# A change to a kernel

A Trainium2 kernel in raw Bass. Each change is traced through the code before it is run; then its result is given, and at the end why.

## The inputs

From the reference program:

~~~python
D_MODEL = 1024
BATCH = 1
SEQ = 512
DEPTH = 1
GRID_W = 64
MLA_HEADS = 8
MLA_NOPE = 64
MLA_ROPE = 32
MLA_V = 64
MLA_QK = MLA_NOPE + MLA_ROPE
Q_LORA = 256
KV_LORA = 128
MLA_WIDTH = MLA_HEADS * MLA_V
ROPE_THETA = 10000.0
Q_BLOCK = 128
NA_HEADS = 8
NA_DH = 64
NA_WIDTH = NA_HEADS * NA_DH
NA_KR_MAX = 8
NA_KC = 16
MIX_WIDTH = MLA_WIDTH + NA_WIDTH
OFF_CQ = 0
OFF_CKV = OFF_CQ + Q_LORA
OFF_KPE = OFF_CKV + KV_LORA
OFF_NA = OFF_KPE + MLA_ROPE
IN_COLS = OFF_NA + 3 * NA_WIDTH
N_GROUPS = 4
EXPERTS_PER_GROUP = 4
N_EXPERTS = N_GROUPS * EXPERTS_PER_GROUP
TOP_K_IN_GROUP = 2
D_EXPERT = 256
EPS = 1e-6
kernel_name = 'hybrid_mla_natten_hiermoe_encoder'
_drawn_inputs = setup_inputs
def setup_inputs(seed: int = 0) -> dict:
    key = jax.random.key(seed)
    ks = jax.random.split(key, 24)
    L, D = DEPTH, D_MODEL
    f32 = jnp.float32
    def nrm(k, shape, scale):
        return jax.random.normal(k, shape, f32) * scale
    def gain(k, shape):
        return 1.0 + 0.05 * jax.random.normal(k, shape, f32)
    return {
        'x': jax.random.normal(ks[0], (BATCH, SEQ, D), f32),
        'g_mix_norm': gain(ks[1], (L, D)),
        'w_in': nrm(ks[2], (L, D, IN_COLS), D ** -0.5),
        'g_q_a': gain(ks[3], (L, Q_LORA)),
        'w_q_b': nrm(ks[4], (L, Q_LORA, MLA_HEADS * MLA_QK), Q_LORA ** -0.5),
        'g_kv_a': gain(ks[5], (L, KV_LORA)),
        'w_kv_b': nrm(ks[6], (L, KV_LORA, MLA_HEADS * (MLA_NOPE + MLA_V)), KV_LORA ** -0.5),
        'g_mla_q': gain(ks[7], (L, MLA_QK)),
        'g_mla_k': gain(ks[8], (L, MLA_QK)),
        'g_na_q': gain(ks[9], (L, NA_DH)),
        'g_na_k': gain(ks[10], (L, NA_DH)),
        'na_rpb': nrm(ks[11], (L, NA_HEADS, 2 * NA_KR_MAX - 1, 2 * NA_KC - 1), 0.1),
        'g_mla_out': gain(ks[12], (L, MLA_WIDTH)),
        'g_na_out': gain(ks[13], (L, NA_WIDTH)),
        'w_out': nrm(ks[14], (L, MIX_WIDTH, D), MIX_WIDTH ** -0.5),
        'g_ffn_norm': gain(ks[15], (L, D)),
        'w_router_group': nrm(ks[16], (L, D, N_GROUPS), D ** -0.5),
        'b_router_group': nrm(ks[17], (L, N_GROUPS), 0.01),
        'w_router_expert': nrm(ks[18], (L, D, N_EXPERTS), D ** -0.5),
        'b_router_expert': nrm(ks[19], (L, N_EXPERTS), 0.01),
        'w_gate': nrm(ks[20], (L, N_EXPERTS, D, D_EXPERT), D ** -0.5),
        'w_up': nrm(ks[21], (L, N_EXPERTS, D, D_EXPERT), D ** -0.5),
        'w_down': nrm(ks[22], (L, N_EXPERTS, D_EXPERT, D), D_EXPERT ** -0.5),
    }
def setup_inputs(seed=0):
    import zlib
    import numpy as np
    out = dict(_drawn_inputs(seed))
    spreads = {}
    factors = {'b_router_group': 16.044, 'b_router_expert': 8.0}
    for name, (base, spread) in spreads.items():
        noise = np.random.default_rng([zlib.crc32(name.encode()), seed]).standard_normal(out[name].shape)
        drawn = base * np.exp(spread * noise) if base else spread * noise
        out[name] = __import__('jax').numpy.asarray(drawn.astype(out[name].dtype))
    for name, factor in factors.items():
        out[name] = (out[name] * factor).astype(out[name].dtype)
    return out
~~~

## The kernel

This version passes the check below. Parts that the changes do not touch are left out, as marked.

~~~python
import math
import numpy as np
import concourse.bass as bass
from concourse import mybir
from contextlib import ExitStack
P = 128
SEQ, D_MODEL = 512, 1024
T = SEQ // P
KD = D_MODEL // P
GRID_W = 64
ROWS = SEQ // GRID_W
TCOLS = GRID_W // T
ROPE_BASE = 10000.0
H = 8
NOPE, ROPE, DV = 64, 32, 64
QK = NOPE + ROPE
# ... lines 17 to 19 left out
NAW = H * DH
# ... lines 21 to 28 left out
G, EPG = 4, 4
E = G * EPG
F = 256
EPS = 1e-6
NEG = -1.0e30
C_MIX, C_LAT, C_OUT, C_FFN = 0, 8, 11, 19
C_QG, C_KG, C_NQ, C_NK = 27, 28, 29, 30
NCOL = 31
R_QPE, R_KPE, R_INVN, R_INVQ, R_BIAS = 0, 32, 64, 67, 70
NROW = R_BIAS + G + E
TOP = 2
CAP, BLK = 96, 32
ITEMS = E * CAP // P
EXTRA = TOP * SEQ // (CAP + 1)
FAR = 1 << 20
RING = 5
K_TRI, K_ONE, K_E, K_BASE, K_I = 0, P, 2 * P, 2 * P + E, 2 * P + 2 * E
K_GRP = K_I + EXTRA
# ... lines 47 to 53 stand in the diff
R_TOK, R_W0, R_W1, R_E0 = range(D_MODEL, ROW)
def build(nc, x, cols_d, rows_d, rope_d, rpb_d, consts_d, w_in_lat, w_in_k, w_in_q, w_in_v, w_qb, w_kvb, w_out, w_r,
          w_gu_d, w_dn_d, out):
    fp32 = mybir.dt.float32
# ... lines 58 to 60 left out
    AX = mybir.AxisListType
    ctx = ExitStack()
    with ctx:
        def sem(name):
            return ctx.enter_context(nc.semaphore(name))
        KB = 256
        arena = ctx.enter_context(nc.sbuf_tensor("arena", [P, 204 * KB], fp32))
        small = ctx.enter_context(nc.sbuf_tensor("small", [P, 980], fp32))
        def at(kb, *shape, parts=P):
            n = math.prod(shape)
            a = arena[0:parts, int(kb * KB):int(kb * KB) + n]
            if len(shape) == 2:
                return a.rearrange("p (a b) -> p a b", a=shape[0])
            if len(shape) == 3:
                return a.rearrange("p (a b c) -> p a b c", a=shape[0], b=shape[1])
            return a
        rope_cos, rope_sin = at(146.5, T, ROPE), at(203.5, T, ROPE)
        x_sb = at(0, T, D_MODEL)
# ... lines 79 to 96 left out
        naq = at(147, T, NAW)
        nak = at(155, T, NAW)
# ... lines 99 to 109 left out
        mixTB = at(144, 4, P)
        mixTL = at(110, 4, P)
        osq = [at(116, 4, P), at(142, 4, P)]
# ... lines 113 to 119 stand in the diff
        w_dn = [at(kb, 2, D_MODEL) for kb in (80, 171, 195, 179, 187)]
        xg = [at(154.9375 + 4.015625 * i, ROW) for i in range(3)]
        xT = [at(147, KD, P), at(167, KD, P)]
        sil = [at(140, F), at(141, F)]
# ... lines 124 to 127 left out
        sels = at(109, T, 64)
# ... lines 129 to 133 left out
        ident = at(203, P)
        pos = [0]
        def sm(*shape):
            n = math.prod(shape)
            a = small[:, pos[0]:pos[0] + n]
            pos[0] += n
            if len(shape) == 2:
                a = a.rearrange("p (a b) -> p a b", a=shape[0])
            if len(shape) == 3:
                a = a.rearrange("p (a b c) -> p a b c", a=shape[0], b=shape[1])
            return a
        cols = sm(NCOL)
# ... lines 146 to 157 left out
        kpe_tmp = sm(ROPE)
        logits = sm(T, E)
        slots = [sm(T, TOP).bitcast(i32) for _ in range(2)]
        slot_f = sm(3, T, TOP)
        most = sm(1)
        most_i = sm(1).bitcast(i32)
# ... lines 164 to 169 stand in the diff
        ms_x1 = sm(T)
        rs_x1 = sm(T)
        ms_o = sm(2, T)
        rs_o = sm(2, T)
        bank = [ctx.enter_context(nc.psum_tensor(f"bank{i}", [P, 512], fp32)) for i in range(8)]
        TPB = [bank[0], bank[1]]
        MMB = bank[2:6]
        SB = [bank[2], bank[3]]
# ... lines 178 to 184 stand in the diff
        s_x = [sem(f"x_in{t}") for t in range(T)]
        s_win = [sem(f"w_in_in{g}") for g in range(4)]
        s_wlat = sem("w_lat_first_half_in")
# ... lines 188 to 190 left out
        s_sqx, s_tp = sem("x_squared"), sem("transposed")
        s_tpe = [sem("bank0_read_by_dve"), sem("bank1_read_by_dve")]
        s_tpa = [sem("bank0_read_by_act"), sem("bank1_read_by_act")]
# ... lines 194 to 200 left out
        s_mx, s_ex = sem("max_ready"), sem("exps_ready")
# ... lines 202 to 207 left out
        s_x1sq, s_h2s, s_lg, s_lgr = sem("x1_squared"), sem("h2_ready"), sem("logits_ready"), sem("logits_read")
        s_var, s_sqrt, s_root = sem("variance_ready"), sem("deviation_ready"), sem("root_ready")
        s_nakr = sem("nak_scales_ready")
        s_k, s_zeros, s_zero = sem("constants_in"), sem("zeros_ready"), sem("slots_zeroed")
        s_pick, s_exps, s_sel = sem("tops_ready"), sem("top_exps_ready"), sem("choice_ready")
# ... lines 213 to 219 stand in the diff
        s_tt, s_te = sem("expert_transposed"), sem("expert_transposes_read")
        s_gu, s_sil, s_hid = sem("gate_up_ready"), sem("silu_ready"), sem("hidden_ready")
        s_dn, s_ya, s_yv = sem("down_ready"), sem("y_left_copied"), sem("y_right_copied")
# ... lines 223 to 225 left out
        MU = T * H
# ... lines 227 to 232 left out
        order = [("x", t, b) for t in range(T) for b in range(2)]
        order += [("lat", t, 0) for t in range(T)]
        order += [(w, t, b) for t in range(T) for w in ("k", "q") for b in range(2)]
        for s in range(PAIRS):
            order += [("p", *divmod(2 * s, H))] + ([SIDE_A[s]] if s in SIDE_A else [])
            order += [("p", *divmod(2 * s + 1, H))] + ([SIDE_B[s]] if s in SIDE_B else [])
# ... lines 239 to 247 stand in the diff
                u = (MU if kind == "nap" else 0) + t * H + h
                return s_PT[u % 2], u // 2 + 1
            act = kind in BY_ACT
            same = [k[0] not in ("nap", "p") and (k[0] in BY_ACT) == act for k in order[p % 2:p + 1:2]]
            return (s_tpa if act else s_tpe)[p % 2], sum(same)
# ... lines 253 to 269 left out
        group = {key: n for n, key in enumerate(groups)}
        ROUTER_AT = {9: 0, 12: 1}
        LOGITS_AT = {9: 0, 13: 1, 15: 2}
        RANKS_AT = {10: 0, 14: 1}
        LAST_Q = PAIRS - H // 2
# ... lines 275 to 288 stand in the diff
            eng.wait_ge(s_most, 1)
            tiles = eng.value_load(most_i[0:1, 0:1], min_val=0, max_val=EXTRA)
            with ExitStack() as more:
                for i in range(1, EXTRA):
# ... lines 293 to 309 left out
        def _(sp):
            sp.dma_start(x_sb[:, 0, :], x[0]).then_inc(s_x[0], 16)
# ... lines 312 to 336 left out
            def load_dn(n, e):
                sp.dma_start(w_dn[n % RING], row(w_dn_d, e)).then_inc(s_wdn[n % RING], 16)
            def row(w, e):
                return (w[e:e + 1] if isinstance(e, int) else w[bass.ds(e, 1)]).rearrange("o q p f -> p (o q) f")
            def expert(n):
                if n < E:
                    return n
                sp.wait_ge(s_extra, 1)
                return sp.value_load(x_expert[0:1, n - E:n - E + 1], min_val=0, max_val=E - 1)
            sp.wait_ge(s_tp, turn["q", T - 1, 1] + 1)
            load_wo(0)
            sp.dma_start(w_r_sb, w_r).then_inc(s_wr, 16)
            sp.dma_start(konst, consts_d).then_inc(s_k, 16)
            load_dn(0, 0)
            sp.wait_ge(s_mm, NAV + T)
            load_wo(1)
            load_gu(0, 0)
            sp.wait_ge(s_S, MU)
            load_gu(1, 1)
            for half in range(2):
                sp.wait_ge(s_pv[half], MU // 2)
            load_dn(1, 1)
            sp.wait_ge(s_y, group["a", T - 1, 1] + 1)
            load_gu(3, 3)
            sp.wait_ge(s_S, 2 * MU)
            load_dn(3, 3)
# ... lines 363 to 368 stand in the diff
            sp.wait_ge(s_y, len(groups))
            load_gu(4, 4)
            for t in range(T):
                sp.wait_ge(s_x1, group["b", t, 1] + 1)
                sp.dma_start(out[t], x_sb[:, t, :]).then_inc(s_out, 16)
            for g in range(LAST):
                for n in range(RING, E + 1):
                    if last_item(n - RING) == g:
                        sp.wait_ge(s_gu, g + 1)
                        load_gu(n, expert(n))
                for n in range(RING, E + 1):
                    if last_item(n - RING) == g - 1:
                        sp.wait_ge(s_dn, 2 * g)
                        load_dn(n, expert(n))
            def extra_sp(g):
                n = E + g - ITEMS
                sp.wait_ge(s_dn, 2 * g)
# ... lines 386 to 388 left out
                sp.wait_ge(s_tt, turn_x(g - 3, 1) + 1)
                sp.wait_ge(s_tag, g - 2)
                sp.dma_start(xg[g % 3], x_dram[g * P:(g + 1) * P, :]).then_inc(s_xg[g % 3], 16)
            passes(sp, extra_sp)
            sp.wait_ge(s_out, 16 * T)
# ... lines 394 to 396 left out
        def _(pool):
            n = [0]
            def link(ins):
                n[0] += 1
                ins.then_inc(c_pool, 1)
                pool.wait_ge(c_pool, n[0])
# ... lines 403 to 460 left out
            for w, (name, buf) in enumerate((("nak", nak), ("naq", naq))):
                if w:
                    pool.wait_ge(s_root, root["naq", 0] + 1)
                else:
                    pool.wait_ge(s_nakr, 1)
                for t in range(T):
                    v = buf[:, t, :].rearrange("p (h d) -> p h d", h=H)
                    nc.gpsimd.tensor_tensor(v, v, rs_na[:, w, t, :].unsqueeze(2).to_broadcast([P, H, DH]),
                                            ALU.mult).then_inc(s_nan, 1)
            def out_root(half, t):
                pool.wait_ge(*bank_read(turn["ms", half, t]))
# ... lines 472 to 475 left out
            def send(t, k, at_slot, rows, done):
                nc.gpsimd.indirect_dma_start(
                    out=x_dram,
                    out_offset=bass.IndirectOffsetOnAxis(ap=at_slot[:, t, k:k + 1], axis=0),
                    in_=h2s[t], in_offset=None,
                    bounds_check=rows * P - 1, oob_is_err=False).then_inc(done, 16)
            def dispatch(t):
                pool.wait_ge(s_zero, 16)
                pool.wait_ge(s_h2s, t + 1)
# ... lines 485 to 491 stand in the diff
            x1_root(0)
            out_root(1, 1)
            dispatch(0)
# ... lines 495 to 507 left out
            def add(g):
# ... lines 509 to 511 left out
                nc.gpsimd.indirect_dma_start(
                    out=out_rows, out_offset=bass.IndirectOffsetOnAxis(ap=tag_row[:, g, 0:1], axis=0),
                    in_=y_sb[g % 3], in_offset=None,
                    bounds_check=SEQ - 1, oob_is_err=False, compute_op=ALU.add).then_inc(s_add[g % 3], 16)
# ... lines 516 to 533 left out
        def _(act):
# ... lines 535 to 539 left out
            def link(ins):
                n[0] += 1
                ins.then_inc(c_act, 1)
                act.wait_ge(c_act, n[0])
# ... lines 544 to 547 left out
            def projection(name, t, dst, width):
# ... lines 549 to 551 left out
                nc.scalar.activation(dst[:, t, :], product_bank(i)[:, 0:width], ACT.Copy,
                                     scale=rs_x[:, t:t + 1]).then_inc(s_mme, 1)
# ... lines 554 to 571 left out
            def turned(name, t):
                dst, col = (kT, C_KG) if name == "k" else (qT, C_QG)
                for b in range(2):
                    p = turn[name, t, b]
                    act.wait_ge(s_tp, p + 1)
                    nc.scalar.activation(dst[:, 4 * b:4 * b + 4, t * P:(t + 1) * P],
                                         TPB[p % 2][0:QK, :].rearrange("p (a b) -> p a b", a=4), ACT.Copy,
                                         scale=cols[0:QK, col:col + 1]).then_inc(s_tpa[p % 2], 1)
            def na_turned(name, t):
                dst, col = (nakT, C_NK) if name == "nak" else (naqT, C_NQ)
                p = turn[name, t, 0]
                act.wait_ge(s_tp, p + 1)
                nc.scalar.activation(dst[:, :, t * P:(t + 1) * P],
                                     TPB[p % 2][:, :].rearrange("p (a b) -> p a b", a=4), ACT.Copy,
                                     scale=cols[:, col:col + 1]).then_inc(s_tpa[p % 2], 1)
            def scaled(u, probs):
                t, h = divmod(u % MU, H)
                act.wait_ge(s_rs, u + 1)
                nc.scalar.activation(probs, probs, ACT.Copy,
                                     scale=rsum[:, t % 2, u // MU, h:h + 1]).then_inc(s_ps, 1)
            def out_squares(half, t):
                act.wait_ge(s_oe, half * T + t + 1)
                act.wait_ge(s_osum, half * T + t)
                nc.scalar.activation(osq[half], OB[t % 2][:, :].rearrange("p (a b) -> p a b", a=4), ACT.Square,
                                     scale=NAW ** -0.5).then_inc(s_osq, 1)
            def last_squares(pair):
                for parity in range(2):
                    act.wait_ge(s_pv[parity], PAIRS + LAST_Q + pair + 1)
                act.wait_ge(s_osum, 2 * T - 1)
                nc.scalar.activation(osq[1][:, pair, :], OB[1][:, pair * P:(pair + 1) * P], ACT.Square,
# ... lines 602 to 608 stand in the diff
                act.wait_ge(s_root, root["x1", t] + 1)
                nc.scalar.activation(h2s[t][:, 0:D_MODEL], x_sb[:, t, :], ACT.Copy, scale=rs_x1[:, t:t + 1]).then_inc(s_h2s, 1)
            def top_exps(t):
                act.wait_ge(s_pick, t + 1)
# ... lines 613 to 698 left out
                    h2_rows((9, 12, 15).index(e))
            last_squares(2)
            last_squares(3)
# ... lines 702 to 718 stand in the diff
                    act.wait_ge(s_hid, g - 1)
                nc.scalar.activation(sil[g % 2], GU[g % 2][:, 0:F], ACT.Silu).then_inc(s_sil, 1)
            def left_y(g):
# ... lines 722 to 725 left out
                nc.scalar.activation(y_sb[g % 3][:, 0:512], YR[g % 2][0][:, :], ACT.Copy,
                                     scale=tag_sb[:, g, 0:1]).then_inc(s_ya, 1)
            for g in range(LAST + 1):
                silu(g)
                if g + 4 <= LAST:
                    if g + 4 == LAST:
                        act.wait_ge(s_over, 16 * TOP * T)
# ... lines 733 to 741 left out
        def _(dve):
            n = [0]
            def link(ins):
                n[0] += 1
                ins.then_inc(c_dve, 1)
                dve.wait_ge(c_dve, n[0])
# ... lines 748 to 761 left out
            for t in range(T):
                dve.wait_ge(s_sqr, t + 1)
                for j, (a, b) in enumerate(((0, Q_LORA), (Q_LORA, Q_LORA + KV_LORA), (Q_LORA + KV_LORA, LAT))):
                    last = nc.vector.tensor_reduce(ms_lat[:, t, j:j + 1], sq[t % 2][:, a:b], AX.X, ALU.add)
# ... lines 766 to 851 left out
            def side_turn(key):
                kind, t, b = key
                if kind == "ms":
                    p = turn[key]
                    dve.wait_ge(s_tp, p + 1)
                    nc.vector.tensor_copy(ms_o[:, t, b:b + 1], TPB[p % 2][:, 0:1]).then_inc(s_tpe[p % 2], 1)
                if kind == "h2":
                    with_gain(h2T[t % 2][:, 4 * b:4 * b + 4, :], key, 4, C_FFN + 4 * b)
            def add_projected(key):
                kind, t, b = key
# ... lines 862 to 867 left out
            def logits_out(t):
# ... lines 869 to 876 left out
                nc.vector.scalar_tensor_tensor(logits[:, t, :], RB[t][:, G:G + E], rs_x1[:, t:t + 1],
                                               rows[:, R_BIAS + G:R_BIAS + G + E], ALU.mult, ALU.add).then_inc(s_lgr, 1)
                dve.wait_ge(s_lgr, t + 1)
# ... lines 880 to 887 left out
                nc.vector.tensor_scalar(r[:, 75:76], em[:, 0:1], -1.0, None, ALU.mult).then_inc(s_pick, 1)
                link(nc.vector.tensor_copy(ef, ei[:, 0:2].bitcast(u32)))
                nc.vector.tensor_scalar(r[:, 80:96], konst[:, K_E:K_E + E], ef[:, 0:1], None, ALU.is_equal)
                link(nc.vector.tensor_scalar(r[:, 96:112], konst[:, K_E:K_E + E], ef[:, 1:2], None, ALU.is_equal))
                nc.vector.tensor_tensor(sels[:, t, 0:E], r[:, 80:96], r[:, 96:112], ALU.add).then_inc(s_sel, 1)
            def chosen(t, k):
                return route[:, t, 80 + E * k:80 + E * (k + 1)]
# ... lines 895 to 904 stand in the diff
                                                        accum_out=slot_f[:, 0, t, k:k + 1]))
                nc.vector.tensor_copy(slots[0][:, t, :], slot_f[:, 0, t, :]).then_inc(s_slot, 1)
            def weights_out(t):
# ... lines 908 to 914 left out
                nc.vector.tensor_copy(h2s[t][:, R_TOK:R_TOK + 1], konst[:, K_ROW + t:K_ROW + t + 1]).then_inc(s_wts, 1)
# ... lines 916 to 921 left out
            def score_max(u):
# ... lines 923 to 925 left out
                nc.vector.tensor_reduce(nmax[:, u % 2, u % H:u % H + 1], SB[u % 2][:, :], AX.X, ALU.max,
                                        negate=True).then_inc(s_mx, 1)
# ... lines 928 to 951 left out
            def biased(n):
                t, h = divmod(n, H)
                lo, hi = WIN[t]
                kind = 0 if t == 0 else 2 if t == T - 1 else 1
# ... lines 956 to 999 left out
            side_turn(("h2", T - 1, 1))
            weights_out(2)
            ranks_out(2)
            logits_out(T - 1)
            weights_out(T - 1)
# ... lines 1005 to 1011 stand in the diff
                    link(nc.vector.scalar_tensor_tensor(x_tmp, counts, float(bound), x_tmp, ALU.is_gt, ALU.add))
                a, b = x_start, x_end
                link(nc.vector.tensor_copy(a, x_tmp))
# ... lines 1015 to 1026 left out
            def slots_out():
                link(nc.vector.scalar_tensor_tensor(x_adj, x_start, float(P), konst[:, K_BASE:K_BASE + E],
                                                    ALU.mult, ALU.subtract))
                link(nc.vector.tensor_scalar(x_adj, x_adj, float(ITEMS * P - CAP), 1.0 / FAR, ALU.add, ALU.mult))
                over, slot = sels[:, :, 3 * E:4 * E], sels[:, :, 2 * E:3 * E]
                link(nc.vector.tensor_tensor(over, over, x_adj.unsqueeze(1).to_broadcast([P, T, E]), ALU.mult))
                link(nc.vector.tensor_tensor(slot, slot, over, ALU.add))
                for k in range(TOP):
                    link(nc.vector.tensor_tensor(x_prod[:, :, k, :], route[:, :, 80 + E * k:80 + E * (k + 1)], slot, ALU.mult))
                link(nc.vector.tensor_reduce(slot_f[:, 1], x_prod, AX.X, ALU.add))
                link(nc.vector.tensor_scalar(slot_f[:, 2], slot_f[:, 1], ITEMS * P - 0.5, float(FAR), ALU.is_lt, ALU.mult))
                link(nc.vector.tensor_tensor(slot_f[:, 2], slot_f[:, 2], slot_f[:, 1], ALU.add))
                nc.vector.tensor_copy(slots[1], slot_f[:, 2]).then_inc(s_final, 1)
            def x_read(g):
                for b in range(2):
                    n = turn_x(g, b)
                    dve.wait_ge(s_tt, n + 1)
                    if b == 0 and g >= 2:
                        dve.wait_ge(s_gu, g - 1)
                    nc.vector.tensor_tensor(xT[g % 2][:, 4 * b:4 * b + 4, :],
                                            (YR[1] if g == 1 else TPB)[b][:, :].rearrange("p (a b) -> p a b", a=4),
                                            cols[:, C_FFN + 4 * b:C_FFN + 4 * b + 4].unsqueeze(2)
                                            .to_broadcast([P, 4, P]), ALU.mult).then_inc(s_te, 1)
            def hidden(g):
                dve.wait_ge(s_sil, g + 1)
                if g >= 2:
                    dve.wait_ge(s_tt, turn_h(g - 2) + 1)
                nc.vector.tensor_tensor(hid[g % 2], sil[g % 2], GU[g % 2][:, F:2 * F], ALU.mult).then_inc(s_hid, 1)
            def hidden_read(g):
                n = turn_h(g)
                dve.wait_ge(s_tt, n + 1)
                if g >= 2:
                    dve.wait_ge(s_dn, 2 * g - 2)
                nc.vector.tensor_copy(hidT[g % 2], GU[g % 2][:, 0:2 * P].rearrange("p (a b) -> p a b", a=2))\
                    .then_inc(s_te, 1)
            def right_y(g):
                dve.wait_ge(s_dn, 2 * g + 2)
                if g >= 3:
                    dve.wait_ge(s_add[g % 3], added_before(g))
                nc.vector.tensor_scalar(y_sb[g % 3][:, 512:1024], YR[g % 2][1][:, :], tag_sb[:, g, 0:1], None,
                                        ALU.mult).then_inc(s_yv, 1)
            def tile_tags(g):
                dve.wait_ge(s_xg[g % 3], 16 * (g // 3 + 1))
                row = xg[g % 3]
                mine = konst[:, K_MINE + g:K_MINE + g + 1] if g < ITEMS else x_number[:, g - ITEMS:g - ITEMS + 1]
                nc.vector.scalar_tensor_tensor(tag_sb[:, g, 1:2], row[:, R_E0:R_E0 + 1], mine, row[:, R_W0:R_W0 + 1],
                                               ALU.is_equal, ALU.mult)
                link(nc.vector.scalar_tensor_tensor(tag_sb[:, g, 0:1], row[:, R_E0:R_E0 + 1], mine,
# ... lines 1075 to 1095 stand in the diff
                tile_tags(g)
                hidden(g)
                hidden_read(g)
                right_y(g)
            passes(dve, extra_dve)
        @block.tensor
        def _(pe):
            def transposes(key, blocks):
                p = turn[key]
                if p >= 2:
                    pe.wait_ge(*bank_read(p - 2))
                for b, s in enumerate(blocks):
                    last = nc.tensor.transpose(TPB[p % 2][0:s.shape[-1], b * P:(b + 1) * P], s, ident)
                last.then_inc(s_tp, 1)
            def four(buf, b):
                return [buf[:, (4 * b + j) * P:(4 * b + j + 1) * P] for j in range(4)]
# ... lines 1112 to 1116 left out
            def hT_ready(t):
                for b in range(2):
                    pe.wait_ge(*bank_read(turn["x", t, b]))
# ... lines 1120 to 1124 left out
            def projection_chunk(name, t, k, w, width):
                i = product[name, t]
                last = nc.tensor.matmul(product_bank(i)[:, 0:width], hT[:, k, t * P:(t + 1) * P], w[:, k, :],
# ... lines 1128 to 1157 left out
            for t in range(T):
                pe.wait_ge(*bank_read(turn["lat", t, 0]))
                i = product["q0", t]
                for lo, hi, w in ((0, 512, "q"), (512, H * QK, "q"), (0, 512, "kv"), (512, H * (NOPE + DV), "kv")):
                    bank_free(i)
                    for k in ((0, 1) if w == "q" else (2,)):
                        rhs = wqb_sb[:, k, lo:hi] if w == "q" else wkvb_sb[:, lo:hi]
                        last = nc.tensor.matmul(product_bank(i)[:, 0:hi - lo], latT[:, k, t * P:(t + 1) * P], rhs,
# ... lines 1166 to 1203 left out
            def value_pair(key, s, v, first, blocks):
# ... lines 1205 to 1207 left out
                for b in range(blocks):
                    for j in range(2):
                        h = 2 * pair + j
                        last = nc.tensor.matmul(OB[t % 2][DV * j:DV * (j + 1), pair * P:(pair + 1) * P],
# ... lines 1212 to 1233 left out
            def na_values(s):
                t, pair = divmod(s, H // 2)
                if pair == 0:
                    accumulator_free(T + t)
                    if t == T - 1:
                        pe.wait_ge(s_cnt, 1)
# ... lines 1240 to 1244 left out
            def side_turn(key):
                kind, t, b = key
                if kind in ("nak", "naq"):
                    w = ("nak", "naq").index(kind)
                    pe.wait_ge(s_nan, w * T + t + 1)
                    transposes(key, four((nak, naq)[w][:, t, :], 0))
                if kind == "ms":
                    p = turn[key]
                    pe.wait_ge(*bank_read(p - 2))
                    pe.wait_ge(s_k, 16)
                    if t * T + b + 1 < 2 * T:
                        pe.wait_ge(s_osum, t * T + b + 1)
                        last = nc.tensor.matmul(TPB[p % 2][:, 0:1], osum, konst[:, K_ONE:K_ONE + 1], start=True, stop=True)
                    else:
                        for pair in range(4):
                            pe.wait_ge(s_lsq, pair + 1)
                            last = nc.tensor.matmul(TPB[p % 2][:, 0:1], osq[1][:, pair, :], konst[:, K_ONE:K_ONE + 1],
                                                    start=(pair == 0), stop=(pair == 3))
                    last.then_inc(s_tp, 1)
# ... lines 1264 to 1269 stand in the diff
                g = group[key]
                if part == 0:
                    pe.wait_ge(s_wo[half], 16)
# ... lines 1273 to 1279 left out
                for k in (2 * part, 2 * part + 1):
                    last = nc.tensor.matmul(YB[b][:, :], src[:, k, :], w_o[half][:, k, b * 512:(b + 1) * 512],
                                            start=(k == 0), stop=(k == 3))
                if part == 1:
                    last.then_inc(s_y, 1)
            def last_projection(b, pair):
# ... lines 1286 to 1288 left out
                last = nc.tensor.matmul(YB[b][:, :], mixTL[:, pair, :], w_o[1][:, pair, b * 512:(b + 1) * 512],
                                        start=(pair == 0), stop=(pair == 3))
                if pair == 3:
                    last.then_inc(s_y, 1)
            def router(t, halves=(0, 1)):
                for b in halves:
                    pe.wait_ge(*bank_read(turn["h2", t, b]))
# ... lines 1296 to 1300 left out
                    if b == 0 and t == 2:
                        pe.wait_ge(s_cnt, t)
                    for k in range(4 * b, 4 * b + 4):
                        last = nc.tensor.matmul(RB[t][:, 0:G + E], h2T[t % 2][:, k, :], w_r_sb[:, k, :],
                                                start=(k == 0), stop=(k == KD - 1))
                if b == 1:
                    last.then_inc(s_lg, 1)
            def ranks(t):
# ... lines 1309 to 1316 stand in the diff
                for b in range(2):
                    pe.wait_ge(*bank_read(turn["k", t, b]))
            pe.wait_ge(s_win[3], 16)
# ... lines 1320 to 1352 left out
            for s in range(MU // 2):
# ... lines 1354 to 1359 left out
                for n in (2 * s, 2 * s + 1):
                    pe.wait_ge(s_ps, MU + n + 1)
# ... lines 1362 to 1382 left out
            ranks(2)
            side_turn(("h2", T - 1, 0))
            pe.wait_ge(s_lm, 4)
# ... lines 1386 to 1428 stand in the diff
                    last = nc.tensor.transpose(GU[g % 2][:, k * P:(k + 1) * P], hid[g % 2][:, k * P:(k + 1) * P], ident)
# ... lines 1430 to 1435 stand in the diff
                for n in sorted(set(loads_of(g))):
                    pe.wait_ge(s_wdn[n % RING], 16 * (n // RING + 1))
                for half in range(2):
                    for k in range(2):
                        for b, n in enumerate(loads_of(g)):
                            last = nc.tensor.matmul(YR[g % 2][half][BLK * b:BLK * (b + 1), :],
                                                    hidT[g % 2][:, k, BLK * b:BLK * (b + 1)],
# ... lines 1443 to 1453 stand in the diff
                hid_turns(g)
            down(LAST)
            def extra_pe(g):
                x_turns(g)
                gate_up(g)
# ... lines 1459 to 1461 left out
def kernel(**inputs):
# ... lines 1463 to 1471 left out
    cols = np.concatenate([
# ... lines 1473 to 1482 left out
    def by_part(lo, hi):
        return a["w_in"][0][:, lo:hi].reshape(KD, P, hi - lo).transpose(1, 0, 2).reshape(P, -1)
    inv = ROPE_BASE ** (-np.arange(ROPE // 4, dtype=f32) / (ROPE // 4))
    tok = np.arange(SEQ)
    ang = np.stack([(tok // GRID_W)[:, None] * inv, (tok % GRID_W)[:, None] * inv], axis=1)
    cos = np.stack([np.cos(ang), np.cos(ang)], axis=2).reshape(SEQ, ROPE)
# ... lines 1489 to 1498 stand in the diff
    arrays = {
        "x": tiled(a["x"][0]), "cols": cols, "rows": rows, "rope": rope,
        "rpb": np.pad(a["na_rpb"].reshape(-1), RPB_PAD)[::-1], "consts": konst, "w_in_lat": by_part(0, LAT),
# ... lines 1502 to 1517 left out
~~~

## The check

Each version is built for the chip and then run in the instruction-level simulator with its race detector on. The run must end, and the outputs must be finite and agree with the reference within bounds. A version can fail by a data race, a semaphore race, a deadlock, NaN or inf, wrong values, a read of memory that it has not written, or a refusal by the build. The simulator fills memory that was never written with NaN and refuses most reads of bytes that still belong to an earlier tile. The race detector takes semaphore waits and drains, with what follows from them, as order. Queue order serves between TensorE's matmuls and transposes, except in the row-tile case below; on another engine it does not order a compute instruction's write after an earlier compute instruction's read, whatever the distance. It also counts as data races, when nothing orders them, two engines on one PSUM bank and 32-partition quadrant, reads included; two matmuls from different row tiles of one tiling mode into one bank and quadrant; and two Pool instructions in which different Q7 cores both read or both write the same 16 partitions, the cores being counted from each operand's start partition. A wait on an engine's compute instruction covers its earlier compute instructions. Most reads of SBUF or PSUM bytes last written under another tensor's name are refused, padding included.

## Change 1, to the kernel above

~~~diff
--- before.py
+++ after.py
@@ -47,7 +47,10 @@
 K_ROW = K_GRP + E
 K_CUT = K_ROW + T
 K_MINE = K_CUT + 1
-NK = K_MINE + ITEMS
+K_LOW = K_MINE + ITEMS
+K_FLOOR = K_LOW + E
+NK = K_FLOOR + E
+EARLY = P // BLK
 TILES = ITEMS + EXTRA
 PLACES = [EPG * (n % G) + n // G for n in range(E)]
 ROW = D_MODEL + 4
@@ -113,7 +116,6 @@
         osum = at(146, P)
         h2s = [at(92.875 + 4.015625 * t, ROW) for t in range(T)]
         h2T = [at(147, KD, P), at(114, KD, P)]
-        junk = at(151, D_MODEL)
         w_r_sb = at(88, KD, G + E)
         konst = at(89, NK)
         w_gu = [at(kb, KD, 2 * F) for kb in (16, 48, 120, 32, 64)]
@@ -164,6 +166,7 @@
         x_number = sm(EXTRA)
         x_expert = sm(EXTRA).bitcast(i32)
         counts = sm(E)
+        pads = sm(E)
         nmax = sm(2, H)
         ssum = sm(2, 2, H)
         rsum = sm(2, 2, H)
@@ -178,7 +181,7 @@
         RB = [bank[5], bank[4], bank[4], bank[2]]
         OB = [bank[4], bank[5]]
         KB_OF = [bank[5], bank[4], bank[4], bank[5]]
-        GU = [bank[2], bank[3]]
+        GU = [bank[3], bank[2]]
         YR = [[bank[4], bank[5]], [bank[6], bank[7]]]
         YB = [bank[6], bank[7]]
         s_id, s_cols, s_rows, s_rope = sem("identity_in"), sem("cols_in"), sem("rows_in"), sem("rope_in")
@@ -213,7 +216,9 @@
         s_rank, s_cnt, s_slot = sem("ranks_ready"), sem("ranks_read"), sem("slots_ready")
         s_counted, s_countr = sem("experts_counted"), sem("expert_counts_read")
         s_most, s_extra, s_final = sem("most_ready"), sem("extra_experts_ready"), sem("final_slots_ready")
-        s_disp, s_over = sem("rows_dispatched"), sem("overflow_dispatched")
+        s_disp = [sem("first_rows_dispatched"), sem("last_rows_dispatched")]
+        s_pad, s_over = sem("first_places_padded"), sem("overflow_dispatched")
+        s_first = sem("first_tile_turned_read")
         s_wgu = [sem(f"w_gate_up_in{r}") for r in range(RING)]
         s_wdn = [sem(f"w_down_in{r}") for r in range(RING)]
         s_xg = [sem(f"item_rows_in{r}") for r in range(3)]
@@ -239,9 +244,9 @@
         for s in range(PAIRS):
             order += [("nap", *divmod(2 * s, H)), ("nap", *divmod(2 * s + 1, H))]
             order += SIDE_TURNS.get(s, [])
-        order += [("ms", 1, T - 1), ("h2", T - 1, 0), ("h2", T - 1, 1)]
+        order += [("ms", 1, T - 1), ("h2", T - 1, 0), ("h2", T - 1, 1), ("early", 0, 0), ("early", 0, 1)]
         turn = {key: n for n, key in enumerate(order)}
-        BY_ACT = ("k", "q", "nak", "naq")
+        BY_ACT = ("k", "q", "nak", "naq", "early")
         def bank_read(p):
             kind, t, h = order[p]
             if kind in ("nap", "p"):
@@ -275,14 +280,23 @@
         x_dram = nc.dram_tensor("slot_rows", ((ITEMS + EXTRA) * P, ROW), fp32, kind="Internal").ap()
         out_rows = out.rearrange("t p d -> (t p) d")
         LAST = ITEMS
+        turned = [("h", 0)]
+        for g in range(1, LAST + 1):
+            turned += [("x", i, b) for i in ((1, 2, 3) if g == 1 else (g + 2,) if g + 2 <= LAST else ()) for b in range(2)]
+            turned += [("h", g)]
+        for g in range(LAST + 1, TILES):
+            turned += [("x", g, 0), ("x", g, 1), ("h", g)]
+        turned_at = {key: n for n, key in enumerate(turned)}
         def turn_x(g, b):
-            return 2 * g + b if g < 2 else 3 * g - 2 + b if g <= LAST else 3 * g + b
+            return turned_at["x", g, b]
         def turn_h(g):
-            return 3 * g + 6 if g < LAST - 1 else 2 * LAST + g + 2 if g <= LAST else 3 * g + 2
+            return turned_at["h", g]
         def loads_of(g):
+            if g < 3:
+                return ([0, 1, 2, 3], [0, 0, 1, 1], [2, 2, 3, 3])[g]
             return [(4 * g + b) // 3 if g < ITEMS else E + g - ITEMS for b in range(4)]
         def last_item(n):
-            return (CAP * n + CAP - 1) // P if n < E else ITEMS + n - E
+            return max(g for g in range(TILES) if n in loads_of(g))
         def added_before(g):
             return 16 * (g // 3)
         def passes(eng, extra):
@@ -363,6 +377,8 @@
             load_dn(4, 4)
             sp.wait_ge(s_mx, 2 * MU)
             load_gu(2, 2)
+            sp.wait_ge(s_disp[0], 16 * TOP * 2)
+            sp.dma_start(xg[0], x_dram[0:P, :]).then_inc(s_xg[0], 16)
             for half in range(2):
                 sp.wait_ge(s_pv[half], MU)
             load_dn(2, 2)
@@ -485,7 +501,7 @@
                 pool.wait_ge(s_wts, t + 1)
                 pool.wait_ge(s_slot, t + 1)
                 for k in range(TOP):
-                    send(t, k, slots[0], ITEMS, s_disp)
+                    send(t, k, slots[0], ITEMS, s_disp[t // 2])
             for t in range(T):
                 out_root(0, t)
             out_root(1, 0)
@@ -602,7 +618,7 @@
                                      scale=NAW ** -0.5).then_inc(s_lsq, 1)
             def x1_squares(t):
                 act.wait_ge(s_x1, group["b", t, 1] + 1)
-                link(nc.scalar.activation(junk, x_sb[:, t, :], ACT.Square, scale=D_MODEL ** -0.5,
+                link(nc.scalar.activation(h2s[t][:, 0:D_MODEL], x_sb[:, t, :], ACT.Square, scale=D_MODEL ** -0.5,
                                           accum_out=ms_x1[:, t:t + 1]))
                 act.sem_inc(s_x1sq, 1)
             def h2_rows(t):
@@ -702,17 +718,26 @@
             top_exps(2)
             x1_squares(T - 1)
             h2_rows(T - 1)
+            for b in range(2):
+                p = turn["early", 0, b]
+                act.wait_ge(s_tp, p + 1)
+                for k in range(4 * b, 4 * b + 4):
+                    last = nc.scalar.activation(xT[0][:, k, :], TPB[p % 2][:, (k - 4 * b) * P:(k - 4 * b + 1) * P], ACT.Copy,
+                                                scale=cols[:, C_FFN + k:C_FFN + k + 1])
+                last.then_inc(s_tpa[p % 2], 1)
             top_exps(T - 1)
-            nc.scalar.activation(junk[:, 0:1], junk[:, 0:1], ACT.Silu)
+            nc.scalar.activation(sil[0][:, 0:1], h2s[T - 1][:, 0:1], ACT.Silu)
             def load_x(g):
+                if g == 3:
+                    act.wait_ge(s_tp, turn["early", 0, 1] + 1)
+                if g > 3:
+                    act.wait_ge(s_tt, turn_x(g - 3, 1) + 1)
                 if g >= 3:
-                    act.wait_ge(s_tt, turn_x(g - 3, 1) + 1)
                     act.wait_ge(s_tag, g - 2)
                 nc.scalar.dma_start(xg[g % 3], x_dram[g * P:(g + 1) * P, :]).then_inc(s_xg[g % 3], 16)
-            act.wait_ge(s_disp, 16 * TOP * T)
-            for g in range(3):
+            act.wait_ge(s_disp[1], 16 * TOP * 2)
+            for g in range(1, 4):
                 load_x(g)
-            load_x(3)
             def silu(g):
                 act.wait_ge(s_gu, g + 1)
                 if g >= 2:
@@ -895,10 +920,16 @@
             def ranks_out(t):
                 early, slot, over = (sels[:, t, E * i:E * (i + 1)] for i in (1, 2, 3))
                 dve.wait_ge(s_rank, t + 1)
+                if t == 1:
+                    link(nc.vector.tensor_tensor(pads, konst[:, K_FLOOR:K_FLOOR + E], KB_OF[t][:, 64:64 + E], ALU.subtract))
+                    nc.vector.tensor_scalar(pads, pads, 0.0, None, ALU.max).then_inc(s_pad, 1)
+                nc.vector.scalar_tensor_tensor(early, KB_OF[t][:, 32:32 + E], BLK - 0.5, konst[:, K_LOW:K_LOW + E],
+                                               ALU.is_lt, ALU.mult)
                 nc.vector.tensor_tensor(slot, KB_OF[t][:, 32:32 + E], konst[:, K_BASE:K_BASE + E], ALU.add)
                 nc.vector.tensor_scalar(over, KB_OF[t][:, 32:32 + E], CAP - 0.5, float(FAR), ALU.is_gt, ALU.mult).then_inc(s_cnt, 1)
                 dve.wait_ge(s_cnt, t + 1)
-                link(nc.vector.tensor_tensor(early, slot, over, ALU.add))
+                link(nc.vector.tensor_tensor(early, early, slot, ALU.add))
+                link(nc.vector.tensor_tensor(early, early, over, ALU.add))
                 for k in range(TOP):
                     link(nc.vector.tensor_tensor_reduce(out=route[:, t, 112:128], in0=chosen(t, k), in1=early, scale=1.0,
                                                         scalar=0.0, op0=ALU.mult, op1=ALU.add,
@@ -1005,7 +1036,7 @@
             ranks_out(T - 1)
             def extras_out():
                 dve.wait_ge(s_counted, 1)
-                nc.vector.tensor_copy(counts, bank[3][:, 0:E]).then_inc(s_countr, 1)
+                nc.vector.tensor_copy(counts, bank[4][:, 0:E]).then_inc(s_countr, 1)
                 dve.wait_ge(s_countr, 1)
                 link(nc.vector.tensor_scalar(x_tmp, counts, float(CAP), None, ALU.is_gt))
                 for bound in range(CAP + P, SEQ, P):
@@ -1075,21 +1106,23 @@
                                                     row[:, R_W1:R_W1 + 1], ALU.not_equal, ALU.mult))
                 nc.vector.tensor_tensor(tag_row[:, g, :], row[:, R_TOK:R_TOK + 1], konst[:, K_CUT:K_CUT + 1], ALU.add)
                 nc.vector.tensor_tensor(tag_sb[:, g, 0:1], tag_sb[:, g, 0:1], tag_sb[:, g, 1:2], ALU.add).then_inc(s_tag, 1)
-            x_read(0)
             tile_tags(0)
-            x_read(1)
-            tile_tags(1)
             extras_out()
-            for g in range(LAST + 1):
+            hidden(0)
+            hidden_read(0)
+            slots_out()
+            right_y(0)
+            for g in range(1, 3):
+                x_read(g)
+                tile_tags(g)
+            for g in range(1, LAST + 1):
                 hidden(g)
-                if g > 0:
+                if g > 1:
                     right_y(g - 1)
                 if g + 2 <= LAST:
                     x_read(g + 2)
                     tile_tags(g + 2)
                 hidden_read(g)
-                if g == 0:
-                    slots_out()
             right_y(LAST)
             def extra_dve(g):
                 x_read(g)
@@ -1264,6 +1297,9 @@
                 if kind == "h2":
                     pe.wait_ge(s_x1, group["b", t, b] + 1)
                     transposes(key, four(x_sb[:, t, :], b))
+                if kind == "early":
+                    pe.wait_ge(s_xg[0], 16)
+                    transposes(key, four(xg[0], b))
             def out_projection(key, part):
                 kind, t, b = key
                 half = 1 if kind == "b" else 0
@@ -1309,8 +1345,15 @@
                 pe.wait_ge(s_k, 16)
                 pe.wait_ge(s_sel, t + 1)
                 for i in range(t + 1):
+                    if i == t == 2:
+                        pe.wait_ge(s_pad, 1)
+                        nc.tensor.matmul(KB_OF[t][:, 32:32 + E], ident, pads, start=False, stop=False)
                     last = nc.tensor.matmul(KB_OF[t][:, 32:32 + E], konst[:, K_ONE:K_ONE + P] if i < t else konst[:, K_TRI:K_TRI + P],
                                             sels[:, i, 0:E], start=(i == 0), stop=(i == t))
+                if t == 1:
+                    for i in range(2):
+                        last = nc.tensor.matmul(KB_OF[t][:, 64:64 + E], konst[:, K_ONE:K_ONE + P], sels[:, i, 0:E],
+                                                start=(i == 0), stop=(i == 1))
                 last.then_inc(s_rank, 1)
             pe.wait_ge(s_mme, mme_after(NAV - 3))
             for t in range(T):
@@ -1386,43 +1429,50 @@
             for i in range(T - 1):
                 nc.tensor.matmul(KB_OF[T - 1][:, 32:32 + E], konst[:, K_ONE:K_ONE + P], sels[:, i, 0:E],
                                  start=(i == 0), stop=False)
+            nc.tensor.matmul(KB_OF[T - 1][:, 32:32 + E], ident, pads, start=False, stop=False)
             router(T - 1, (0,))
             side_turn(("h2", T - 1, 1))
             router(T - 1, (1,))
-            pe.wait_ge(s_sel, T)
-            nc.tensor.matmul(KB_OF[T - 1][:, 32:32 + E], konst[:, K_TRI:K_TRI + P], sels[:, T - 1, 0:E],
-                             start=False, stop=True).then_inc(s_rank, 1)
-            for t in range(T):
-                last = nc.tensor.matmul(bank[3][:, 0:E], konst[:, K_ONE:K_ONE + P], sels[:, t, 0:E],
-                                        start=(t == 0), stop=(t == T - 1))
-            last.then_inc(s_counted, 1)
-            for p in (len(order) - 2, len(order) - 1):
-                pe.wait_ge(*bank_read(p))
+            for b in range(2):
+                side_turn(("early", 0, b))
+            def counted():
+                pe.wait_ge(s_sel, T)
+                nc.tensor.matmul(KB_OF[T - 1][:, 32:32 + E], konst[:, K_TRI:K_TRI + P], sels[:, T - 1, 0:E],
+                                 start=False, stop=True).then_inc(s_rank, 1)
+                pe.wait_ge(s_cnt, T - 1)
+                for t in range(T):
+                    nc.tensor.matmul(bank[4][:, 0:E], konst[:, K_ONE:K_ONE + P], sels[:, t, 0:E], start=(t == 0), stop=False)
+                nc.tensor.matmul(bank[4][:, 0:E], ident, pads, start=False, stop=True).then_inc(s_counted, 1)
             def x_turns(g):
                 into = YR[1] if g == 1 else TPB
                 pe.wait_ge(s_xg[g % 3], 16 * (g // 3 + 1))
                 for b in range(2):
-                    if g >= 2:
-                        pe.wait_ge(s_te, turn_x(g - 1 if g > 2 else 0, b) + 1)
+                    if g > 2:
+                        pe.wait_ge(s_te, turn_x(g - 1, b) + 1)
                     for i in range(4):
                         k = 4 * b + i
                         last = nc.tensor.transpose(into[b][:, i * P:(i + 1) * P], xg[g % 3][:, k * P:(k + 1) * P], ident)
                     last.then_inc(s_tt, 1)
-            def gate_up(g):
-                pe.wait_ge(s_te, turn_x(g, 1) + 1)
-                if g == 0:
-                    pe.wait_ge(s_cnt, T)
-                if g == 1:
-                    pe.wait_ge(s_countr, 1)
-                if g >= 2:
-                    pe.wait_ge(s_hid, g - 1)
-                for n in sorted(set(loads_of(g))):
-                    pe.wait_ge(s_wgu[n % RING], 16 * (n // RING + 1))
-                for k in range(KD):
+            def gate_up(g, steps=range(KD)):
+                if 0 in steps:
+                    if g == 0:
+                        for b in range(2):
+                            pe.wait_ge(*bank_read(turn["early", 0, b]))
+                        pe.wait_ge(s_mx, 2 * MU)
+                    else:
+                        pe.wait_ge(s_te, turn_x(g, 1) + 1)
+                    if g == 1:
+                        pe.wait_ge(s_lgr, T)
+                    if g >= 2:
+                        pe.wait_ge(s_hid, g - 1)
+                    for n in sorted(set(loads_of(g))):
+                        pe.wait_ge(s_wgu[n % RING], 16 * (n // RING + 1))
+                for k in steps:
                     for b, n in enumerate(loads_of(g)):
                         last = nc.tensor.matmul(GU[g % 2][BLK * b:BLK * (b + 1), :], xT[g % 2][:, k, BLK * b:BLK * (b + 1)],
                                                 w_gu[n % RING][:, k, :], start=(k == 0), stop=(k == KD - 1))
-                last.then_inc(s_gu, 1)
+                if KD - 1 in steps:
+                    last.then_inc(s_gu, 1)
             def hid_turns(g):
                 pe.wait_ge(s_hid, g + 1)
                 for k in range(2):
@@ -1430,6 +1480,9 @@
                 last.then_inc(s_tt, 1)
             def down(g):
                 pe.wait_ge(s_te, turn_h(g) + 1)
+                if g == 0:
+                    pe.wait_ge(s_cnt, T)
+                    pe.wait_ge(s_countr, 1)
                 if g >= 2:
                     pe.wait_ge(s_ya, g - 1)
                     pe.wait_ge(s_yv, g - 1)
@@ -1443,11 +1496,16 @@
                                                     w_dn[n % RING][:, k, half * 512:(half + 1) * 512],
                                                     start=(k == 0), stop=(k == 1))
                     last.then_inc(s_dn, 1)
-            x_turns(0)
+            gate_up(0, range(2))
+            counted()
+            gate_up(0, range(2, KD))
+            hid_turns(0)
+            down(0)
             x_turns(1)
-            for g in range(LAST + 1):
+            x_turns(2)
+            for g in range(1, LAST + 1):
                 gate_up(g)
-                if g > 0:
+                if g > 1:
                     down(g - 1)
                 if g + 2 <= LAST:
                     x_turns(g + 2)
@@ -1489,10 +1547,15 @@
     sin = np.stack([-np.sin(ang), np.sin(ang)], axis=2).reshape(SEQ, ROPE)
     rope = np.stack([tiled(cos.astype(f32)), tiled(sin.astype(f32))]).transpose(0, 2, 1, 3)
     p = np.arange(P, dtype=f32)
+    mine = (P * p[:ITEMS] + p[:, None]) // CAP
+    mine[:, 0] = p // BLK
+    for g in (1, 2):
+        mine[:, g] = 2 * (g - 1) + p // (2 * BLK)
     konst = np.concatenate([
         np.triu(np.ones((P, P), f32), 1), np.ones((P, P), f32), np.tile(p[:E], (P, 1)),
-        np.tile(CAP * p[:E], (P, 1)), np.tile(p[:EXTRA], (P, 1)), np.tile(p[:E] % G, (P, 1)), p[:, None] + P * p[:T] - FAR,
-        np.full((P, 1), FAR), (P * p[:ITEMS] + p[:, None]) // CAP], axis=1).astype(f32)
+        np.tile(np.where(p[:E] < EARLY, P - BLK + 2 * BLK * p[:E], CAP * p[:E]), (P, 1)), np.tile(p[:EXTRA], (P, 1)), np.tile(p[:E] % G, (P, 1)), p[:, None] + P * p[:T] - FAR,
+        np.full((P, 1), FAR), mine, np.tile(np.where(p[:E] < EARLY, BLK - P - BLK * p[:E], 0), (P, 1)),
+        np.tile(np.where(p[:E] < EARLY, BLK, 0), (P, 1))], axis=1).astype(f32)
     def by_expert(v, blocks):
         v = v[PLACES].reshape(E, blocks, P, -1).transpose(0, 2, 1, 3).reshape(E, P, -1, D_MODEL)
         return v.transpose(0, 2, 1, 3)
~~~

### Trace

1. Hunks in order.
- Constants: K_LOW, K_FLOOR, EARLY added; NK grows.
- `junk` (151 KB) removed; `pads = sm(E)` added.
- GU swaps to bank[3], bank[2].
- s_disp becomes two semaphores; s_pad added; s_first is unused.
- `order` gains two "early" turns, read by ACT.
- `turned` table; loads_of(0..2), last_item.
- SP loads xg[0] after s_disp[0]; Pool dispatch increments s_disp[t // 2].
- x1_squares writes h2s[t]; ACT evacuates early turns into xT[0]; dummy Silu goes to sil[0]; load_x(1..3).
- ranks_out: pads, K_LOW. Counts move to bank[4]. DVE tail reordered.
- PE: ranks, counted(), split gate_up(0), new order. Host constants.

2. Constants: EXTRA = 1024//97 = 10, so K_I 288, K_GRP 298, K_ROW 314, K_CUT 318, K_MINE 319, K_LOW 331, K_FLOOR 347, NK 363. The host concatenation has the same order and widths. konst ends at 89 + 363/256 = 90.42 KB, below h2s at 92.875; views in the omitted lines cannot be checked. `pads` takes 16 more floats of `small`; the total cannot be formed.

3. Slot values. For e<4, base is 96+64e and low is -96-32e. Rank 31, expert 3: 31+288-192 = 127. Rank 32, expert 0: 128; expert 2: 256; rank 95, expert 3: 383. loads_of(1) = [0,0,1,1], loads_of(2) = [2,2,3,3], and `mine` agrees. Overflow: rank + base + 128·x_start - base + 1536 - 96, where base cancels. Non-overflow slots stay below 1536 and get FAR.

4. Can tokens of t=2,3 land in tile 0? pads = max(0, 32 - count over t=0,1), equal on all partitions because the all-ones matmul broadcasts; `ident` times pads adds it to ranks 2 and 3 and to the counts. Their ranks are therefore at least 32. Holes keep zeroed rows: weight 0, tag row FAR, out of bounds. Values hold.

5. Could SP's read of rows 0..127 race with dispatch(2), dispatch(3)? Rows are disjoint by step 4. Dispatch 0 and 1 give 4×16 = 64 on s_disp[0], which SP awaits. ACT awaits only s_disp[1] ≥ 64 for load_x(1), but its earlier `act.wait_ge(s_tp, p + 1)` follows PE's s_xg[0] wait, which follows SP's wait. Ordered.

6. xg[0] covers 154.94–158.95 KB, over naq's tail and nak. Their transposes precede the scores, hence s_mx 2*MU. The overlapping junk is gone. Other views there, if any, are left out.

7. xT[0] at 147 is h2T[0]. Router(2), its last reader, precedes the early transposes on PE; ACT's s_tp wait covers it. xg[0] is reloaded by load_x(3) after both early turns and s_tag 1, so PE and DVE reads are finished. s_xg[0] goes 16, then 32, ordered after both waits for 16.

8. PSUM. ranks(1) writes bank4 columns 32 and 64 sequentially; the second start clears only bits of a finished group. DVE's pads read precedes s_cnt 2, which router(2) awaits. counted() waits s_cnt 3 before bank4. KB_OF[3] in bank5 keeps its open group while router(3) uses bank2, early turns banks 0/1, gate_up(0) bank3. down(0) on banks 4/5 waits s_cnt 4 and s_countr.

9. Is bank3 still read by ACT exponentials at gate_up(0)? PE earlier waits `s_ps, MU + n + 1` up to 64, issued by ACT after the exponentials. Closed. gate_up(1) on bank2 waits s_lgr 4, closing RB[3].

10. Pads on DVE: link, then max with s_pad; ranks(2) on PE waits it, and the tail matmul comes later on PE. `early` is written before `over`; the s_cnt wait covers it, and links order both in-place adds. Each DVE operation has one PSUM input.

11. Turn counts: h0=0, x1=1,2, x2=3,4, x3=5,6, h1=7, x4=8,9, h2=10. PE: hid(0), x1, x2, gate_up(1), x3, hid(1), gate_up(2), down(1), x4. DVE increments s_te in the same order. gate_up(3) reuses bank2 after down(1), which awaited turn_h(1)+1 = 8. For g=12 no x turn remains; extras continue x,x,h.

12. Ring: last_item(0)=last_item(1)=1, (2)=(3)=2, (4)=3, (11)=8. SP loads w_gu 5 and 6 after s_gu 2, 7 and 8 after s_gu 3, w_dn 5 and 6 after s_dn 4. gate_up(3) needs 4 and 5. In time, and no buffer is overwritten early.

13. Deadlock? Early needs dispatch(1), with ranks_out(1) at side step 14. ACT then does top_exps(3), DVE weights_out(3), PE counted(), DVE ranks_out(3), tile_tags(0), extras_out. Pool dispatch(3) frees load_x(1); s_tag 1 frees load_x(3); silu(0) follows, then hidden(0), hid_turns(0), down(0), right_y(0), x_read(1). ACT's load_x(4) needs s_tt 3 and s_tag 2, neither waiting on ACT work behind it. No cycle in the printed lines; Pool's middle is omitted.

14. The dummy `activation(sil[0][:, 0:1], h2s[T - 1][:, 0:1], ACT.Silu)`: the source was written by h2_rows(3) on ACT without link; formerly junk's write was linked. Is there a wait between? The early s_tp and s_pick 4 do not derive from that copy. The rest of top_exps is omitted and could hold a link. At least eight early activations lie between. The Trainium skill's VectorE page measures that a dependent read immediately after its writer can be stale and that one intervening DVE operation removes it; it gives no such count for ScalarE, whose queue is described as strict FIFO.

15. sil[0] column 0 is then written again by silu(0), with no printed wait that follows from the dummy. Both are ACT writes; the stale value would be replaced before s_sil 1. This and step 14 are read-after-write and write-after-write on one engine, not the write-after-read that distance never excuses. They stay open as the main doubt.

16. No value, bank, ring or cycle fault was found. The riskiest new memory access is SP's early xg[0] read, closed by `sp.wait_ge(s_disp[0], 16 * TOP * 2)` with the pads. The dummy Silu is the only candidate, a data race if ACT queue order with many operations between does not count. The forecast leans narrowly to a pass.

Verdict before the run: it passes the check (chance of passing: 57 in 100).

### Result

The version failed with a data race.

~~~text
RaceCondition: Single-core race (core 0)
READ(arena) without proper synchronization with prior op WRITE(arena) which is Activation instruction #235, but this READ is only synchronized with Activation instructions through #234.
Prior Instruction I-1570 : ACT Activation wait:S[root_ready]>=17 out=[dt.float32@arena_set+26860:[[52224, 128], [1, 1024]]] in=[dt.float32@arena_set+3072:[[52224, 128], [1, 1024]], 0, dt.float32@small_set+910:[[980, 128], [1, 1]], 0] func=ActivationFunctionType.Copy  update:S[h2_ready]++1
Current Instruction I-1584 : ACT Activation out=[dt.float32@arena_set+35840:[[52224, 128], [1, 1]]] in=[dt.float32@arena_set+26860:[[52224, 128], [1, 1]], 0, 1, 0] func=ActivationFunctionType.Silu 
~~~

## Trying a fix

Step 14 named this fault: I-1584, the dummy Silu reading arena+26860 (`h2s[T - 1]`), lacks a wait on I-1570, Activation #235; its order reaches #234. It needs an ordered source. `cols` qualifies; former junk column 151 also avoids step 15's second write to `sil[0]`.

~~~diff
--- before.py
+++ after.py
@@ -727,5 +727,5 @@
                 last.then_inc(s_tpa[p % 2], 1)
             top_exps(T - 1)
-            nc.scalar.activation(sil[0][:, 0:1], h2s[T - 1][:, 0:1], ACT.Silu)
+            nc.scalar.activation(at(151, 1), cols[:, C_FFN:C_FFN + 1], ACT.Silu)
             def load_x(g):
                 if g == 3:
~~~

The early activations on ACT already read `cols` as their scale, so the source needs no new wait. Column 151 KB lies between `xT[0]`, ending at 151, and `xg[0]`, starting at 154.94, and the passing version's dummy wrote it too. No count or space changes. The remaining risk is a later fault hidden by this stop, chiefly dispatch of the last rows beside the early `xg[0]` read, or an omitted view. Chance of passing: 69 in 100.

The patched version passed the check.

The patched version was not run on a chip. The patch cures the fault: the dummy Silu no longer depends on the unordered copy, and no wait was added or overlap given up. Step 15's pair is gone too, though no run tested it alone. `naq`, from 147 to 155 KB, covers the new target column as well; ACT's wait for `cols` and any further view there stand in lines left out, and the run met no fault in either. `EXTRA` remains to mend: with `pads` in the counts, the worst-case bound is 11 extra tiles, and it is 10.

## Why change 1 failed

The check's stated rule decides: semaphore waits and drains, with what follows from them, give order, and queue order serves between TensorE's matmuls and transposes, except in the row-tile case, but not between ScalarE's compute instructions. Before the change the source was `junk`, whose writer in `x1_squares` stood inside `link`.

For the reported pair only the checker objects: the dummy's result is discarded, since `silu(0)` rewrites `sil[0]`, so a stale input could reach no output as long as that rewrite lands after the dummy's write (not run).

The trace in hindsight. Step 14 quoted the exact pair and found no wait, then weakened the finding by counting "at least eight early activations" and by citing a VectorE measurement and ScalarE's strict FIFO queue. That measurement concerns stale data on the chip, not what the checker counts as order. ScalarE's strict FIFO is queue order, which the check does not count here.

Step 15 went wrong in treating distance as unusable only for a write after a read; TensorE aside, a same-engine read or write after a write needs order from a wait or a drain too. The printed code showed the contrast: `x1_squares` wraps its write in `link(...)`, while `h2_rows` has only `.then_inc(s_h2s, 1)`. Following `s_disp[0]` back to dispatches 0 and 1, which need `s_h2s` only up to 2, shows that the early `s_tp` waits do not cover the fourth copy.

Step 16 then named the right candidate but leaned to a pass. Step 15's second pair, the dummy's write to `sil[0]` against `silu(0)`, was not reported.

The trace also missed a capacity bound. Step 2 computed `EXTRA` as 10 and did not ask whether that still suffices once `pads` enters the counts. With up to 32 pads, an early expert can overflow at 65 picks instead of 97, so an upper bound is 4 + (1024 - 4 × 65) // 97 = 11. Step 16's finding of no value fault therefore left this worst case out. The patched version keeps 10, and its pass says nothing about inputs that need 11.

To carry over. When a change moves an instruction's source to another buffer, look for a wait or a drain that orders it after the new source's last writer. Under this check, on any engine but TensorE, intervening instructions of the same queue do not by themselves replace it, even for a dummy whose result is discarded.
